# A change to a kernel

A Trainium2 kernel in raw Bass. Each change is traced through the code before it is run; then its result is given, and at the end why.

## The inputs

From the reference program:

~~~python
D_MODEL = 1024
BATCH = 1
SEQ = 2048
DEPTH = 1
POOL_WINDOWS = (2, 4, 8, 16)
POOL_GROUP = D_MODEL // 16
D_A = POOL_GROUP * len(POOL_WINDOWS)
N_HEADS = 8
HEAD_DIM = 64
D_B = N_HEADS * HEAD_DIM
Q_BLOCK = 128
SSM_GROUP = 16
D_C = D_MODEL // 4
SSM_GROUPS = D_C // SSM_GROUP
SSM_STATE = 64
DT_MIN = 0.001
DT_MAX = 0.1
DEEPNORM_ALPHA = (2.0 * DEPTH) ** 0.25
DEEPNORM_BETA = (8.0 * DEPTH) ** -0.25
LN_EPS = 1e-5
N_BRANCHES = 3
IN_SIZES = (D_A, D_A,
            D_B, D_B, D_B,
            N_HEADS,
            D_B,
            D_C, D_C,
            N_BRANCHES * D_MODEL)
IN_SPLITS = tuple(int(v) for v in np.cumsum(IN_SIZES)[:-1])
D_IN = int(sum(IN_SIZES))
F_OFFSET = D_A * 2 + D_B * 3
kernel_name = "hybrid_pool_fox_s5_gated_deepnorm"
~~~

The reference program's inputs, by name, type and shape:

~~~text
x: float32 [1, 2048, 1024]
w_in: float32 [1, 1024, 6152]
b_in: float32 [1, 6152]
pool_w: float32 [1, 4, 64, 64]
pool_scale: float32 [1, 256]
ssm_a_re: float32 [1, 16, 64]
ssm_a_im: float32 [1, 16, 64]
ssm_log_dt: float32 [1, 16]
ssm_b_re: float32 [1, 16, 64, 16]
ssm_b_im: float32 [1, 16, 64, 16]
ssm_c_re: float32 [1, 16, 16, 64]
ssm_c_im: float32 [1, 16, 16, 64]
ssm_d: float32 [1, 256]
w_glu: float32 [1, 256, 256]
b_glu: float32 [1, 256]
w_up_a: float32 [1, 256, 1024]
w_up_b: float32 [1, 512, 1024]
w_up_c: float32 [1, 256, 1024]
w_out: float32 [1, 1024, 1024]
ln_g: float32 [1, 1024]
ln_b: float32 [1, 1024]
~~~

## The kernel

This version passes the check below. Parts that the changes do not touch are left out, as marked.

~~~python
from contextlib import ExitStack
import numpy as np
import concourse.bass as bass
from concourse import mybir
F32 = mybir.dt.float32
F32R = mybir.dt.float32r
BF16 = mybir.dt.bfloat16
ACT = mybir.ActivationFunctionType
ALU = mybir.AluOpType
AX_X = mybir.AxisListType.X
P = 128
D = 1024
S = 2048
KT = D // P
HALF = S // 2
BANK = 512
NCH = HALF // BANK
# ... lines 18 to 22 left out
GROUPS, GC = 16, 16
TAU = 8
# ... lines 25 to 33 left out
PAIR_F = PAIR + HEADS
# ... lines 35 to 51 left out
class Kept:
    def __init__(self, nc, ctx, early_at):
        homes = [nc.sbuf_base + i * KEPT_BYTES for i in range(5)]
        homes.append(homes[4] + 8 * HALF)
        ctx.enter_context(nc.sbuf_tensor("kept", [P, KEPT_BYTES + 2 * HALF + 3 * BANK], F32))
        def at(name, home, shape, dt=F32, skip=0):
            return nc.alloc_sbuf_tensor_at(name, shape, dt, offset=homes[home] + skip)
        def sem(name):
            return ctx.enter_context(nc.semaphore(name))
# ... lines 61 to 81 left out
        self.v_bias = at("v_bias", 5, [P, PAIR_F + PAIR])
# ... lines 83 to 114 left out
        self.g_stored = [sem(f"g_stored{i}") for i in range(NCH)]
        self.last_y_stored, self.passed = sem("last_y_stored"), sem("passed")
        self.gate_loaded = [sem(f"gate_loaded{i}") for i in range(3)]
def stage_project(nc, io, scr, kept, ident, x_hi, x_lo, x_raw, w_pair_hi, w_pair_lo, w_pair_raw):
    with ExitStack() as ctx:
        def sb(name, shape, dt=F32):
            return ctx.enter_context(nc.sbuf_tensor(name, shape, dt))
        def sem(name):
            return ctx.enter_context(nc.semaphore(name))
        vb_lo, vb_raw = low_with_raw(nc, ctx, "vb_lo", [P, KT, PAIR_F])
        vb_at = nc.sbuf_base - 4 * KT * PAIR_F
        vb_hi = sb("vb_hi", [P, KT, PAIR_F], F32R)
# ... lines 127 to 135 left out
        v_out, v_sum, f_tok, v_bias = kept.v_out, kept.v_sum, kept.f_tok, kept.v_bias
# ... lines 137 to 145 left out
        zs_y = zs_flat.rearrange("p (t c) -> p t c", t=TAU)
# ... lines 147 to 151 left out
        m_out = sb("m_out", [P, GROUPS, TAU + 1, GC])
        toep = sb("toep", [P, GROUPS, P])
        kern = nc.alloc_sbuf_tensor_at("kern", [GC, GROUPS, P], F32, offset=vb_at)
        fcum = m_in[0:HEADS].rearrange("p g c -> p (g c)")
        bx, by = kept.bx, kept.by
        cx, cy, bb, bw = (sb(n, [P, GROUPS, GC]) for n in ("cx", "cy", "bb", "bw"))
        dT = sb("dT", [GC, GROUPS])
# ... lines 159 to 161 left out
        pw_r, pw_i, po_r, po_i = (sb(n, [P, GROUPS, TAU + 1]) for n in ("pw_r", "pw_i", "po_r", "po_i"))
        rv_r, rv_i = (sb(n, [P, GROUPS, TAU]) for n in ("rv_r", "rv_i"))
# ... lines 164 to 176 left out
        (x_split_hi, x_split, w_split_hi, w_split, bias_in, zeroed, vb_loaded, vb_high, vb_split, v_bias_in, v_done, v_sums,
         v_high, v_low, v_free, f_copied, consts, pool_w_in,
         tile_done, tile_out, sig_ready, aux_full, aux_free, pool_stored, glu_stored, dve_step, pool_step, x_used,
         disc_act, disc_arg, coefs, in_table, out_table, kern_ready, toep_set,
         pooled, v_ready, zc_out, zc_stored, u_loaded, scanned, glu_in, glu_sig, glu_out, yT_in, gelu_done, f_arg, f_exp, f_ln,
         f_done, f_stored) = (
            sem(n) for n in (
                "x_split_hi", "x_split", "w_split_hi", "w_split", "bias_in", "zeroed", "vb_loaded", "vb_high", "vb_split",
                "v_bias_in", "v_done", "v_sums", "v_high", "v_low", "v_free", "f_copied", "consts",
                "pool_w_in", "tile_done", "tile_out", "sig_ready", "aux_full", "aux_free",
                "pool_stored", "glu_stored", "dve_step", "pool_step", "x_used", "disc_act", "disc_arg", "coefs", "in_table", "out_table", "kern_ready", "toep_set", "pooled",
                "v_ready", "zc_out", "zc_stored", "u_loaded", "scanned", "glu_in", "glu_sig", "glu_out", "yT_in", "gelu_done", "f_arg",
# ... lines 189 to 195 stand in the diff
                at += n
        SMALL = [(are[0:64], io["a_re"]), (are[64:P], io["a_re"]), (aim[0:64], io["a_im"]), (aim[64:P], io["a_im"]),
                 (dt[:], io["log_dt"].partition_broadcast(P)),
                 (bx[0:64], io["b_re"]), (bx[64:P], io["b_im"]), (by[0:64], io["b_im"]), (by[64:P], io["b_re"]),
                 (cx[0:64], io["c_re"]), (cx[64:P], io["c_im"]), (cy[0:64], io["c_im"]), (cy[64:P], io["c_re"]),
# ... lines 201 to 206 stand in the diff
        @block.sync
        def _(sp):
# ... lines 209 to 213 left out
            def load_x():
                for k in range(KT):
                    sp.wait_ge(x_used, k + 1)
                    sp.dma_start(x_raw[:, k, :], io["xT"][k * P:(k + 1) * P, HALF:]).then_inc(x_loaded[k], 16)
            w_rows = io["w_tiles"].rearrange("m p (k c) -> (m p) k c", c=P)
            def row(i):
                return w_rows[i * P:(i + 1) * P]
            def load_first():
# ... lines 222 to 224 left out
                for k in range(1, KT, 2):
                    sp.dma_start(x_raw[:, k, 0:BANK], io["xT"][k * P:(k + 1) * P, 0:BANK]).then_inc(x_loaded[k], 16)
                    if k == 1:
                        sp.dma_start(w_raw[0][:, half:], by_k[:, half:]).then_inc(w_loaded[0], 16)
# ... lines 229 to 237 stand in the diff
                sp.dma_start(scr["vS"][tok:tok + P, part * 2 * PAIR:(part + 1) * 2 * PAIR],
                             v_out[i % 2][:].bitcast(F32).rearrange("p h l d -> p (h l d)")).then_inc(v_stored[i % 2], 16)
            for hf in range(2):
                n0 = hf * T_HALF
                if hf == 0:
                    load_first()
                    load_w(row(1), 1)
                    sp.dma_start(bias[:], io["b_tiles"][:, 0:T_HALF]).then_inc(bias_in, 16)
                    for dst, src in SMALL:
                        sp.dma_start(dst, src).then_inc(consts, 16)
                for i in range(T_V0):
# ... lines 249 to 254 left out
                    if i == T_ZC - 1:
                        sp.wait_ge(zc_stored, 16 * T_ZC * (hf + 1))
                        if hf == 1:
                            sp.wait_ge(glu_out, 2)
# ... lines 259 to 266 stand in the diff
                sp.wait_ge(w_split, n0 + T_SIL0)
                for u in range(2):
                    sp.dma_start(b_raw[u][:], row(T_SIL0 + u)).then_inc(w_loaded[u], 16)
# ... lines 270 to 280 left out
                        sp.wait_ge(tile_done, i * 2 + (n0 + T_SIL0 + u + 1))
                        load_w(w_rows[bass.ds(i * (2 * P) + (T_SIL0 + u + 2) * P, P)], u)
                        store(scr["silT"][bass.ds(i * (2 * P) + u * P, P)], hf, u, i * 2 + (n0 + T_SIL0 + u))
# ... lines 284 to 290 stand in the diff
                        load_w(w_rows[bass.ds(i * (2 * P) + (T_QKV0 + u + 2) * P, P)], u)
                        store(scr["qkvT"][bass.ds(i * (2 * P) + u * P, P)], hf, u, i * 2 + (n0 + T_QKV0 + u))
# ... lines 293 to 302 left out
        def _(act):
# ... lines 304 to 310 left out
            def split_first():
                for k in range(0, KT, 2):
                    act.dma_start(x_raw[:, k, 0:BANK], io["xT"][k * P:(k + 1) * P, 0:BANK]).then_inc(x_loaded[k], 16)
# ... lines 314 to 316 left out
                for c in range(NCH):
# ... lines 318 to 333 left out
            for hf in range(2):
                n0 = hf * T_HALF
                if hf == 0:
                    split_first()
                    split_second()
# ... lines 339 to 344 stand in the diff
                    act.wait_ge(disc_arg, 1)
                    act.activation(mag[:], mag[:], ACT.Exp).then_inc(disc_act, 1)
# ... lines 347 to 349 left out
                act.wait_ge(vb_loaded, 16 * (hf + 1))
                if hf == 1:
                    act.wait_ge(aux_full, uses["v", 1] + 4)
                for k in (slice(0, KT // 2), slice(KT // 2, KT)):
                    act.activation(vb_hi[:, k], vb_raw[:, k], ACT.Copy).then_inc(vb_high, 1)
# ... lines 355 to 373 left out
                with act.Fori(0, T_SIL // 2) as i:
                    for u in range(2):
                        act.wait_ge(tile_done, i * 2 + (n0 + T_SIL0 + u + 1))
                        act.wait_ge(tile_out, i * 2 + (n0 + T_SIL0 + u))
# ... lines 378 to 383 stand in the diff
                if hf == 1:
                    act.wait_ge(f_arg, 1)
# ... lines 386 to 403 left out
        def _(dve):
# ... lines 405 to 409 left out
            def split_w(par, n):
                dve.wait_ge(w_split_hi, n + 1)
                dve.tensor_tensor(w_lo[par][:], w_raw[par][:], w_hi[par][:].bitcast(F32),
                                  ALU.subtract).then_inc(w_split, 1)
            def split_second():
                for w_half, high, n, done in ((slice(0, KT // 2), first_hi, 2, first_split),
                                              (slice(KT // 2, KT), w_split_hi, 2, w_split)):
                    dve.wait_ge(high, n)
                    dve.tensor_tensor(w_lo[1][:, w_half], w_raw[1][:, w_half], w_hi[1][:, w_half].bitcast(F32),
                                      ALU.subtract).then_inc(done, 1)
            def split_first():
                w_half = slice(0, KT // 2)
                dve.wait_ge(first_hi, 1)
                dve.tensor_tensor(w_lo[0][:, w_half], w_raw[0][:, w_half], w_hi[0][:, w_half].bitcast(F32),
                                  ALU.subtract).then_inc(first_split, 1)
                for c in range(NCH):
                    for k in range(KT):
                        cols = slice(c * BANK, (c + 1) * BANK)
                        dve.wait_ge(x_split_hi, c * KT + k + 1)
                        dve.tensor_tensor(x_lo[:, k, cols], x_raw[:, k, cols], x_hi[:, k, cols].bitcast(F32),
                                          ALU.subtract).then_inc(x_split, 1)
                        if c == 0 and k == 1:
                            w_half = slice(KT // 2, KT)
                            dve.wait_ge(w_split_hi, 1)
                            dve.tensor_tensor(w_lo[0][:, w_half], w_raw[0][:, w_half], w_hi[0][:, w_half].bitcast(F32),
                                              ALU.subtract).then_inc(w_split, 1)
            def split_x(ks):
                for k in ks:
                    dve.wait_ge(x_split_hi, NCH * KT + k + 1)
                    dve.tensor_tensor(x_lo[:, k, :], x_raw[:, k, :], x_hi[:, k, :].bitcast(F32),
                                      ALU.subtract).then_inc(x_split, 1)
# ... lines 441 to 444 left out
            def discretise():
# ... lines 446 to 470 left out
                link(tt(t2[:], t2[:], t3[:], ALU.subtract))
# ... lines 472 to 483 left out
            def means(hf, i):
# ... lines 485 to 490 left out
                dve.scalar_tensor_tensor(u[0:64, 16:N], pool_a[0:64, 16:N], 1.0 / WINDOWS[2 * i],
                                         u[0:64, 16:N], ALU.mult, ALU.subtract)
                link(dve.scalar_tensor_tensor(u[64:P, 16:N], pool_b[64:P, 16:N], 1.0 / WINDOWS[2 * i + 1],
                                              u[64:P, 16:N], ALU.mult, ALU.subtract))
            def scan_input(hf, i):
# ... lines 496 to 499 left out
                dve.tensor_scalar(zs[:, i].rearrange("p (t c) -> p t c", t=TAU),
                                  tile_ps[i][:].rearrange("p (c t) -> p t c", t=TAU), bias[:, i:i + 1], None,
# ... lines 502 to 504 left out
            def forget_logits(hf):
                for c in range(NCH):
# ... lines 507 to 509 left out
            def sum_v(hf, i):
# ... lines 511 to 514 left out
                dve.tensor_tensor(v_sum[i % 2][:, 0:width], v_ps(i), v_bias[:, (i // TOK) * PAIR_F:(i // TOK) * PAIR_F + width],
# ... lines 516 to 521 left out
            def low_v(hf, i):
                dve.wait_ge(v_high, 2 * TOK * hf + i + 1)
                dve.tensor_tensor(v_out[i % 2][:, :, 1, :], v_sum[i % 2][:, 0:PAIR].rearrange("p (h d) -> p h d", h=4),
                                  v_out[i % 2][:, :, 0, :].bitcast(F32), ALU.subtract).then_inc(v_low, 1)
            def values(hf):
                n0 = hf * T_HALF
                dve.wait_ge(v_bias_in, 16 * (hf + 1))
                if hf == 1:
                    dve.wait_ge(z_stored[1], 8 * (T_SIL + T_QKV))
                for i in range(2 * TOK):
# ... lines 532 to 534 left out
                    if i in (TOK, TOK + 2):
                        u = (i - TOK) // 2
                        dve.wait_ge(w_split_hi, n0 + T_SIL0 + u + 1)
                        dve.tensor_tensor(b_lo[u][:], b_raw[u][:], b_hi[u][:].bitcast(F32),
                                          ALU.subtract).then_inc(w_split, 1)
                    if i == TOK + 3:
                        forget_logits(hf)
                low_v(hf, 2 * TOK - 1)
            def state_inputs(hf):
                if hf == 0:
                    dve.memset(xs[:, :, 0:1], 0.0)
                    link(dve.memset(xw[:, :, 0:1], 0.0))
                for i in range(4):
                    ps = bank("v", hf, i)
                    src = ps[:].rearrange("p (g c) -> p g c", g=4)
                    g4 = slice(4 * i, 4 * i + 4)
                    dve.tensor_copy(xs[:, g4, 1:CHUNKS + 1], src)
                    dve.tensor_copy(xw[0:64, g4, 1:CHUNKS + 1], src[64:P])
                    dve.tensor_copy(xw[64:P, g4, 1:CHUNKS + 1], src[0:64]).then_inc(aux_free, 1)
                dve.wait_ge(aux_free, uses["v", hf] + 4)
                dve.nop().then_inc(v_ready, 1)
            dve.memset(one[:], 1.0)
            for hf in range(2):
# ... lines 558 to 572 left out
                    scan_input(hf, i)
                    split_w(i, n0 + i + 2)
# ... lines 575 to 586 stand in the diff
                dve.wait_ge(tile_out, n0 + T_SIL0)
                for u in range(2):
# ... lines 589 to 601 left out
                def in_tables():
                    for i in range(4):
                        ps = bank("in_table", 0, i)
                        dve.tensor_copy(m_in[:, 4 * i:4 * i + 4, :].rearrange("p g c -> p (g c)"),
                                        ps[:]).then_inc(aux_free, 1)
                def kernels():
                    for i in range(4):
                        ps = bank("kern", 0, i)
                        dve.tensor_copy(kern[:, 4 * i:4 * i + 4, :], ps[0:GC, :].rearrange("p (g c) -> p g c", g=4)
                                        ).then_inc(aux_free, 1)
                    link(dve.tensor_tensor(bb[0:GC, :, :], ident[0:GC, 0:GC].unsqueeze(1).broadcast_to([GC, GROUPS, GC]),
                                           dT[:].unsqueeze(2).broadcast_to([GC, GROUPS, GC]), ALU.mult))
                    dve.wait_ge(aux_free, uses["kern", 0] + 4)
                    dve.tensor_tensor(kern[:, :, 0:GC], kern[:, :, 0:GC], bb[0:GC, :, :], ALU.add
                                      ).then_inc(kern_ready, 1)
# ... lines 617 to 620 left out
                if hf == 0:
                    in_tables()
# ... lines 623 to 633 stand in the diff
                gated(2, 1)
                gated(3, 0)
# ... lines 636 to 671 left out
                else:
                    dve.wait_ge(f_ln, 1)
                    dve.tensor_tensor(fcum, fcum, zf[:], ALU.subtract).then_inc(f_arg, 1)
# ... lines 675 to 678 left out
                for i in range(4):
                    ps = bank("y", hf, i)
                    dst = zs_y[:, :, 64 * i:64 * i + 64].rearrange("p t (g h) -> p g t h", g=4)
                    dve.tensor_copy(dst, ps[:].rearrange("p (g t h) -> p g t h", g=4, t=TAU)).then_inc(aux_free, 1)
# ... lines 683 to 687 left out
                for i in range(4):
                    ps = bank("yT", hf, i)
                    dst = yT[:, i // 2, :].rearrange("p (c t) -> p t c", t=TAU)[:, 4 * (i % 2):4 * (i % 2) + 4, :]
# ... lines 691 to 711 left out
        def _(pe):
# ... lines 713 to 730 left out
            def project(par, n, new_x=False, halves=False, w_hi=w_hi, w_lo=w_lo, between=None):
# ... lines 732 to 735 left out
                for k in range(KT):
                    if halves and k == KT // 2:
                        pe.wait_ge(w_split, n + 1)
                    if new_x:
                        pe.wait_ge(x_split, NCH * KT + k + 1)
# ... lines 741 to 778 left out
            def values(hf):
                n0 = hf * T_HALF
                pe.wait_ge(vb_split, 2 * hf + 1)
                for i in range(2 * TOK):
# ... lines 783 to 790 left out
                    for k in range(KT):
                        if i == 0 and k == KT // 2:
                            pe.wait_ge(vb_split, 2 * hf + 2)
                        if i < TOK:
                            hi, lo = vb_hi[:, k, :], vb_lo[:, k, :]
# ... lines 796 to 798 left out
                        for j, (x, w) in enumerate(((x_hi, hi), (x_hi, lo), (x_lo, hi))):
# ... lines 800 to 805 left out
            def state_inputs(hf):
                pe.wait_ge(u_loaded, 16 * TAU * (hf + 1))
                if hf == 0:
                    pe.wait_ge(aux_free, uses["in_table", 0] + 4)
                for i in range(4):
                    ps = open_bank("v", hf, i)
                    for g in range(4):
                        last = pe.matmul(ps[:, g * P:(g + 1) * P], m_in[:, 4 * i + g, :], u_sb[:, 4 * i + g, :],
                                         start=True, stop=True)
                    last.then_inc(aux_full, 1)
            for hf in range(2):
# ... lines 817 to 825 left out
                for i in range(T_ZA):
                    pe.wait_ge(tile_out, n0 + i + 1)
                    project(i, n0 + T_ZC + i, between=(lambda: state_inputs(1)) if hf and i else None)
# ... lines 829 to 837 left out
                def gated_tile(i, u):
                    pe.wait_ge(tile_out, i * 2 + (n0 + T_SIL0 + u - 1))
                    project(u, i * 2 + (n0 + T_SIL0 + u))
# ... lines 841 to 849 left out
                def in_tables():
                    pe.wait_ge(in_table, 2)
                    for i in range(4):
                        ps = open_bank("in_table", 0, i)
# ... lines 854 to 856 left out
                def kernels():
                    pe.wait_ge(out_table, 1)
                    for i in range(4):
                        ps = open_bank("kern", 0, i)
                        for g in range(4):
                            last = pe.matmul(ps[0:GC, g * P:(g + 1) * P], bb[:, 4 * i + g, :],
                                             m_out[:, 4 * i + g, 0:TAU, :], start=True, stop=True)
                        last.then_inc(aux_full, 1)
# ... lines 865 to 873 stand in the diff
                gated_tile(3, 0)
                pool_products()
                gated_tile(3, 1)
# ... lines 877 to 899 left out
                pe.wait_ge(toep_set, 16 * TAU)
                for i in range(4):
                    ps = open_bank("y", hf, i)
                    for g in range(4):
                        pe.matmul(ps[:, g * P:(g + 1) * P], xs[:, 4 * i + g, 0:CHUNKS], m_out[:, 4 * i + g, 1:, :],
                                  start=True, stop=False)
                        last = pe.matmul(ps[:, g * P:(g + 1) * P], u_sb[:, 4 * i + g, :], toep[:, 4 * i + g, :],
# ... lines 907 to 926 left out
        def _(pool):
# ... lines 928 to 933 left out
            def over_h(a, n):
                return a.unsqueeze(3).broadcast_to([P, a.shape[1], n, GC])
            def over_t(a, n):
                return a.unsqueeze(2).broadcast_to([P, a.shape[1], n, GC])
            def tables():
# ... lines 939 to 941 left out
                for k in range(TAU):
# ... lines 943 to 954 left out
                link(ts(q_i[:, 0, :], pw_i[:, :, TAU], 1.0, None, ALU.mult))
                for j in range(6):
# ... lines 957 to 960 left out
                    tt(q_r[:, j + 1, :], t0[:], t1[:], ALU.subtract)
                    link(tt(q_i[:, j + 1, :], t2[:], t2[:], ALU.add))
                ts(q_s[:], q_i[:], sgn[:, 0:1], None, ALU.mult)
                for t in range(TAU):
                    ts(rv_r[:, :, t], pw_r[:, :, TAU - 1 - t], 1.0, None, ALU.mult)
                    ts(rv_i[:, :, t], pw_i[:, :, TAU - 1 - t], sgn[:, 0:1], None, ALU.mult)
# ... lines 967 to 969 left out
                r = cr[:].unsqueeze(2).broadcast_to([P, GROUPS, GC])
                i = t0[:].unsqueeze(2).broadcast_to([P, GROUPS, GC])
                h0, h1 = xw[:, :, 0:GC], xw[:, :, GC:2 * GC]
# ... lines 973 to 977 left out
                link(tt(bw[:], bw[:], h1, ALU.subtract))
                win = xs[:, :, 0:P].rearrange("p g (t h) -> p g t h", t=TAU)
                part = xw[:, :, 0:P].rearrange("p g (t h) -> p g t h", t=TAU)
                for g in range(0, GROUPS, 8):
                    g8 = slice(g, g + 8)
                    tt(win[:, g8], over_h(rv_r[:, g8], TAU), over_t(bb[:, g8], TAU), ALU.mult)
                    link(tt(part[:, g8], over_h(rv_i[:, g8], TAU), over_t(bw[:, g8], TAU), ALU.mult))
                    tt(win[:, g8], win[:, g8], part[:, g8], ALU.add).then_inc(in_table, 1)
                pool.wait_ge(in_table, 2)
                for g in range(0, GROUPS, 4):
                    g4 = slice(g, g + 4)
                    part = xw[:].rearrange("p g c -> p (g c)")[:, 0:4 * 9 * GC].rearrange(
                        "p (g t h) -> p g t h", g=4, t=TAU + 1)
                    tt(m_out[:, g4], over_h(po_r[:, g4], TAU + 1), over_t(cx[:, g4], TAU + 1), ALU.mult)
                    link(tt(part, over_h(po_i[:, g4], TAU + 1), over_t(cy[:, g4], TAU + 1), ALU.mult))
                    link(tt(m_out[:, g4], m_out[:, g4], part, ALU.add))
                pool.nop().then_inc(out_table, 1)
            def combine(hf, j, dst, src, n):
# ... lines 996 to 1007 left out
                link(tt(xw[:, :, dst], xw[:, :, dst], t[3], ALU.subtract))
# ... lines 1009 to 1017 left out
            pool.memset(toep[:], 0.0).then_inc(zeroed, 1)
            pool.memset(pool_w[:], 0.0).then_inc(zeroed, 1)
            pool.wait_ge(zeroed, 2)
            for w in range(4):
                a = 64 * (w % 2)
                pool.dma_start(pool_w[a:a + 64, w // 2, a:a + 64], io["pool_w"][w]).then_inc(pool_w_in, 16)
            for hf in range(2):
# ... lines 1025 to 1035 stand in the diff
                    d = 1 << j
                    combine(hf, j, slice(2 * d, CHUNKS + 1, 2 * d), slice(d, CHUNKS + 1 - d, 2 * d), CHUNKS // (2 * d))
                for j in reversed(range(6)):
# ... lines 1039 to 1044 left out
                if hf == 1:
# ... lines 1046 to 1054 left out
                    pool.dma_start(kept.f_row[:], scr["fcum"][0:1].partition_broadcast(P)).then_inc(kept.row_loaded, 16)
# ... lines 1056 to 1061 left out
def fill_plan():
    per_piece = 3 * KT
    total = G_TILES * NCH * per_piece
# ... lines 1065 to 1072 left out
    for t, more in enumerate(FILL_SHORT):
# ... lines 1074 to 1078 left out
    for n, s in enumerate(slots):
        before, done = done, done + counts[s]
        for piece in range(before // per_piece, done // per_piece):
            ends[s].append(piece)
            if piece % NCH == NCH - 1 and piece // NCH + 2 <= G_TILES:
                at = W_SPLIT_AT.get(s[0])
                splits[(at, 0) if at else "end"].append(piece // NCH + 2)
# ... lines 1086 to 1095 left out
def stage_attend(nc, io, scr, kept, ident, mask, x_hi, x_lo, x_raw, gw_hi, gw_lo, gw_raw):
    fill_counts, fill_ends, w_splits = fill_plan()
    with ExitStack() as ctx:
        def sb(name, shape, dt=F32):
            return ctx.enter_context(nc.sbuf_tensor(name, shape, dt))
        def sem(name):
            return ctx.enter_context(nc.semaphore(name))
# ... lines 1103 to 1128 left out
        y_stored, y_free = sem("y_stored"), sem("y_free")
# ... lines 1130 to 1150 left out
        def _(sp):
# ... lines 1152 to 1154 left out
            def store(row, now, m2, c):
                sp.wait_ge(g_ready, m2 + (NCH + 1))
# ... lines 1157 to 1159 left out
            for c in range(NCH):
                sp.sem_inc(g_stored[c], 16)
            sp.dma_start(g_bias[:], io["b_tiles"][:, T_HALF:T_HALF + T_GATE]).then_inc(gb_loaded, 16)
            sp.sem_inc(gw_loaded[0], 16)
            load_w((T_HALF + 1) * P, 1)
            for phase in range(2):
                now = (1 - phase) * HALF
                m0 = phase * T_GATE
                with sp.Fori(0, T_GATE // 2 - 1) as i:
                    for u in range(2):
                        for c in range(NCH):
# ... lines 1171 to 1173 left out
                if phase == 1:
                    sp.wait_ge(t_full, (HEADS - 1) * PT_USES + 3)
                    sp.wait_ge(y_stored, 16 * ((HEADS - 1) * 9 + 2))
                    load_inv(sp, kept, scr, 0)
                    for i in range(EARLY):
                        sp.dma_start(kept.early_raw[:, i].rearrange("p k c -> p (k c)"), io["w_up"][i]
                                     ).then_inc(early_loaded, 16)
                for u in range(2):
                    for c in range(NCH):
                        if phase == 0 and u == 1:
                            sp.wait_ge(x_lo_used, NCH * T_GATE - NCH + c + 1)
                            for k in range(0, KT, 2):
                                rows = io["xT"][k * P:(k + 2) * P].rearrange("(k p) t -> p k t", p=P)
                                sp.dma_start(x_raw[:, k:k + 2, c * BANK:(c + 1) * BANK],
                                             rows[:, :, c * BANK:(c + 1) * BANK]).then_inc(x2_loaded[c][k // 2], 16)
                        if phase == 1 and u == 1 and c == 0:
                            sp.wait_ge(x_lo_used, 2 * NCH * T_GATE - NCH + 1)
                            load_wo(sp, kept, io["w_out"], 0)
                        if phase == 1 and u == 0 and c == 1:
# ... lines 1193 to 1200 left out
                            sp.wait_ge(t_full, (HEADS - 1) * PT_USES + pieces_to(Q_TILES - 2) + 2)
# ... lines 1202 to 1209 left out
                    if phase == 1 and u == 0:
                        for i in range(LATE):
                            sp.dma_start(kept.late_raw[:, i].rearrange("p k c -> p (k c)"), io["w_up"][EARLY + i]
                                         ).then_inc(kept.late_loaded, 16)
                        sp.wait_ge(g_done, 2 * NCH * T_GATE - NCH)
                        for i, place in enumerate(kept.free_raw):
                            sp.dma_start(place[:].rearrange("p k c -> p (k c)"), io["w_up"][EARLY + LATE + i]
# ... lines 1217 to 1221 left out
        def _(pool):
# ... lines 1223 to 1228 left out
            def load_f(h):
                pool.dma_start(f_row[:], scr["fcum"][bass.ds(h, 1)].partition_broadcast(P)).then_inc(f_loaded, 16)
            def stored(n):
                pool.wait_ge(y_stored, n)
                pool.sem_inc(y_free, 1)
# ... lines 1234 to 1237 left out
                stored(h9 * 16 + 16 * (p + 1 + more))
            def store_inv(h9, row, tiles, n):
# ... lines 1240 to 1246 stand in the diff
            for u in range(2):
                pool.wait_ge(kept.z_stored[u], 8 * 2 * (T_SIL + T_QKV))
# ... lines 1249 to 1264 left out
        def phases(eng, begin, body):
            begin()
            with eng.Fori(0, PHASE_HEADS - 1) as i:
                body(lambda k, c: i * k + c, lambda k, c: i * k + c)
            body(lambda k, c: (PHASE_HEADS - 1) * k + c, lambda k, c: (PHASE_HEADS - 1) * k + c, turn=True)
            with eng.Fori(0, PHASE_HEADS - 1) as i:
# ... lines 1271 to 1273 left out
        def _(act):
# ... lines 1275 to 1277 left out
            def gates(at, in_phase, slot, last=False):
                for j in splits(slot, last):
                    split_w(at, j)
                for piece in fill_ends[slot]:
                    j, c = divmod(piece, NCH)
                    act.wait_ge(g_done, at(G_TILES * NCH, piece + 1))
                    act.wait_ge(g_stored[c], at(G_TILES * 16, 16 * (j + 1)))
                    act.sem_inc(passed)
# ... lines 1286 to 1297 left out
            def begin():
                split_kq(64)
                act.sem_inc(gw_split_hi, 1)
# ... lines 1301 to 1303 left out
            def high_x(c):
                act.wait_ge(g_done, NCH * T_GATE - NCH + c + 1)
# ... lines 1306 to 1309 left out
            def body(at, in_phase, last=False, turn=False):
# ... lines 1311 to 1319 left out
                for t in range(Q_TILES):
# ... lines 1321 to 1325 left out
                    for j, (n, k0, keys) in enumerate(pieces(t)):
                        if j:
                            gates(at, in_phase, (t, j), last)
                        act.wait_ge(t_full, at(PT_USES, n + 3))
                        act.activation(pt_hi[:, k0 // P:(k0 + keys) // P, (t % 2) * P:(t % 2 + 1) * P],
                                       t_ps[n % 2][:, 0:keys].rearrange("p (k q) -> p k q", q=P),
                                       ACT.Copy).then_inc(t_hi, 1)
# ... lines 1333 to 1353 left out
        def _(dve):
            def split_w(at, j):
                dve.wait_ge(gw_split_hi, at(G_TILES, j + 1))
                dve.tensor_tensor(gw_lo[j % 2][:], gw_raw[j % 2][:], gw_hi[j % 2][:].bitcast(F32),
                                  ALU.subtract).then_inc(gw_split, 1)
            def logits(at, t):
                if t:
                    dve.wait_ge(s_free, at(S_PIECES, pieces_to(t - 1)))
                    dve.sem_inc(passed)
                dve.tensor_tensor(f_last[:], f_row[:, t * P:(t + 1) * P], mask[:], ALU.subtract).then_inc(f_masked, 1)
                for j, (n, k0, keys) in enumerate(pieces(t)):
                    dve.wait_ge(s_full, at(S_PIECES, n + 1))
                    if t >= 2 and j == 0:
                        dve.wait_ge(t_full, at(PT_USES, pieces_to(t - 2) + 2))
                    dve.sem_inc(passed)
# ... lines 1369 to 1373 left out
                    else:
# ... lines 1375 to 1378 left out
                        dve.sem_inc(passed)
# ... lines 1380 to 1384 left out
            def output(at, p, last):
                dve.wait_ge(o_low_ready, at(8, p + 1))
                dve.wait_ge(y_free, at(9, p + (2 if last and p >= 3 else 1)))
                dve.sem_inc(passed)
                dve.tensor_tensor(y_out[p % 2], o_ps[0:HD, 0, :], o_low[:], ALU.add).then_inc(y_ready, 1)
                if last and p == 0:
                    dve.wait_ge(y_free, at(9, 2))
                if p == 7 or (last and p == 0):
                    dve.tensor_copy(inv_row, o_ps[0:Q_TILES, 1, 0:P]).then_inc(y_ready, 1)
            def low_wu(i):
                dve.wait_ge(kept.wu_high, i + 1)
                dve.tensor_tensor(kept.early_lo[i][:], kept.early_raw[:, i],
                                  kept.wu_hi[:, KT - 1 - i].bitcast(F32), ALU.subtract).then_inc(kept.wu_split, 1)
            def split_kq(n2):
                dve.wait_ge(k_hi, n2 - 1)
                dve.tensor_tensor(k_ll[:], k_ll[:].bitcast(F32), k_hh[:].bitcast(F32),
                                  ALU.subtract).then_inc(kq_low, 1)
                dve.wait_ge(k_hi, n2)
                dve.scalar_tensor_tensor(q_st[HD:P], q_st[HD:P].bitcast(F32), HD ** -0.5, q_tmp[HD:P].bitcast(F32),
                                         ALU.mult, ALU.subtract).then_inc(kq_low, 1)
            def begin():
                dve.sem_inc(gw_split, 1)
# ... lines 1407 to 1409 left out
            def low_x(c):
                for k in range(KT):
                    cols = slice(c * BANK, (c + 1) * BANK)
                    dve.wait_ge(x2_hi, c * KT + k + 1)
                    dve.tensor_tensor(x_lo[:, k, cols], x_raw[:, k, cols], x_hi[:, k, cols].bitcast(F32),
                                      ALU.subtract).then_inc(x2_split, 1)
            def body(at, in_phase, last=False, turn=False):
# ... lines 1417 to 1420 left out
                for t in range(Q_TILES):
# ... lines 1422 to 1430 left out
                    for n, k0, keys in pieces(t):
                        dve.wait_ge(t_hi, at(PT_USES, n + 3))
                        part = (slice(None), slice(k0 // P, (k0 + keys) // P), slice((t % 2) * P, (t % 2 + 1) * P))
                        dve.tensor_tensor(pt_lo[part], t_ps[n % 2][:, 0:keys].rearrange("p (k q) -> p k q", q=P),
                                          pt_hi[part].bitcast(F32), ALU.subtract).then_inc(t_lo, 1)
# ... lines 1436 to 1453 left out
        def _(pe):
# ... lines 1455 to 1462 left out
            def turn(at, t, fill):
                pe.wait_ge(p_ready, at(Q_TILES, t + 1))
                for j, (n, k0, keys) in enumerate(pieces(t)):
                    if j:
                        fill((t, j))
                    pe.wait_ge(t_lo, at(PT_USES, n + 1))
# ... lines 1469 to 1471 left out
                    last.then_inc(t_full, 1)
            def values(at, p, final):
                pe.wait_ge(t_lo, at(PT_USES, pieces_to(2 * p + 1) + 2))
# ... lines 1475 to 1479 left out
                for k in range(last_key + 1):
                    q = slice(P, 2 * P) if k == last_key else slice(0, 2 * P)
                    for j, pt in enumerate((pt_hi, pt_lo)):
                        mm = pe.matmul(o_ps[:, 0, q], v_st[:, k, :], pt[:, k, q], start=(k == 0 and j == 0),
                                       stop=(k == last_key and j == 1))
                if p == 7 or (final and p == 0):
                    pe.wait_ge(inv_ready, at(1, 2 if final and p else 1))
                    pe.sem_inc(passed)
                    mm = pe.transpose(o_ps[0:Q_TILES, 1, 0:P], row_inv[:, 0:Q_TILES], ident[:])
                mm.then_inc(o_full, 1)
            def head(at, phase, final=False):
                    filled = [0]
                    def fill(slot):
                        for _ in range(fill_counts[slot]):
                            piece, r = divmod(filled[0], 3 * KT)
                            j, c = divmod(piece, NCH)
# ... lines 1496 to 1502 left out
                            if r == 0:
                                if c == 0:
                                    pe.wait_ge(gw_split, at(G_TILES, j + 1))
                                pe.wait_ge(g_ready, at(G_TILES * NCH, piece + 1))
# ... lines 1507 to 1529 left out
                        turn(at, t, fill)
                    fill("end")
# ... lines 1532 to 1539 stand in the diff
            head(lambda k, c: (HEADS - 1) * k + c, 1, True)
            pe.wait_ge(s_free, HEADS * S_PIECES)
# ... lines 1542 to 1545 left out
def load_wo(eng, kept, w_out, half, pairs=range(KT // 2)):
    cols = slice(half * BANK, (half + 1) * BANK)
    for k in (2 * p for p in pairs):
        eng.dma_start(kept.wo_raw[:, k:k + 2, cols], w_out[:, k:k + 2, cols]).then_inc(kept.wo_loaded[k // 2], 16)
# ... lines 1550 to 1555 left out
def load_inv(eng, kept, scr, b):
    rows = scr["invT"].rearrange("(k p) t -> p k t", p=P)
    for half in range(2):
        k = slice(2 * half, 2 * half + 2)
        eng.dma_start(kept.y_lo[:, 2 + 2 * half:4 + 2 * half].bitcast(F32),
                      rows[:, k, bass.ds(b * BLOCK, BLOCK)]).then_inc(kept.mix_loaded[1], 16)
Y_ORDER = (0, 3, 1, 2)
def split_y(dve, kept, b, first=False, between=None):
# ... lines 1564 to 1576 left out
    def finish(g):
        dve.wait_ge(kept.y_high, b * YG + (order.index(g) + 1))
        dve.tensor_tensor(group(kept.y_lo, g), kept.mix[g][:], group(kept.y_hi, g).bitcast(F32),
                          ALU.subtract).then_inc(kept.y_split, 1)
# ... lines 1581 to 1604 left out
def stage_merge(nc, io, scr, kept, out):
    with ExitStack() as ctx:
        def sb(name, shape, dt=F32):
            return ctx.enter_context(nc.sbuf_tensor(name, shape, dt))
        def sem(name):
            return ctx.enter_context(nc.semaphore(name))
# ... lines 1611 to 1657 left out
        def _(sp):
# ... lines 1659 to 1669 left out
            sp.dma_start(wu_raw[KT - 1].rearrange("p k c -> p (k c)"), io["w_up"][KT - 1]).then_inc(wu_loaded, 16)
# ... lines 1671 to 1744 left out
        def _(dve):
            def low(dst, src, hi, done):
                dve.tensor_tensor(dst, src, hi.bitcast(F32), ALU.subtract).then_inc(done, 1)
# ... lines 1748 to 1753 left out
            def split_m(b, first, d):
                dve.wait_ge(m_high, b * KT + (d + 1))
                dve.scalar_tensor_tensor(m_lo[:, d], gate_of(first, d)[:, 0], 0.5, m_hi[:, d].bitcast(F32), ALU.mult,
                                         ALU.subtract).then_inc(m_split, 1)
# ... lines 1758 to 1762 left out
            def moments(b, m):
# ... lines 1764 to 1769 left out
                dve.sem_inc(kept.passed)
# ... lines 1771 to 1902 left out
        def _(pool):
            def load_x(b, m):
                pool.dma_start(x_t[m][:], io["x_tok"][bass.ds(b * BLOCK + m * P, P)]).then_inc(xt_loaded[m], 16)
# ... lines 1906 to 1932 left out
            pool.dma_start(ln_g[:], io["ln_g"].partition_broadcast(P)).then_inc(ln_loaded, 16)
            pool.dma_start(ln_b[:], io["ln_b"].partition_broadcast(P)).then_inc(ln_loaded, 16)
# ... lines 1935 to 1950 left out
def hybrid_trunk(nc, io, out, stages=3):
# ... lines 1952 to 2000 left out
def kernel(**inputs):
# ... lines 2002 to 2005 left out
    io = {n: nc.dram_tensor(f"in_{n}", a.shape, F32, kind="ExternalInput").ap() for n, a in arrays.items()}
# ... lines 2007 to 2010 left out
~~~

## The check

Each version is built for the chip and then run in the instruction-level simulator with its race detector on. The run must end, and the outputs must be finite and agree with the reference within bounds. A version can fail by a data race, a semaphore race, a deadlock, NaN or inf, wrong values, a read of memory that it has not written, or a refusal by the build. The simulator fills memory that was never written with NaN and refuses most reads of bytes that still belong to an earlier tile.

## Change 1, to the kernel above

~~~diff
--- before.py
+++ after.py
@@ -189,7 +189,7 @@
                 "f_exp", "f_ln", "f_done", "f_stored"))
         uses, at = {}, 0
         for hf in range(2):
-            first = (("f", NCH), ("in_table", 4), ("kern", 4), ("v", 4), ("pool", 4))
+            first = (("f", NCH), ("in_table", 4), ("v", 4), ("kern", 4), ("pool", 4))
             second = (("v", 4), ("f", NCH), ("pool", 4))
             for name, n in (*(second if hf else first), ("y", 4), ("yT", 4), ("glu", 4)):
                 uses[name, hf] = at
@@ -201,6 +201,9 @@
                  (dT[:], io["d_skip"]), (pool_s[:], io["pool_scale"]), (pool_edge[:], io["pool_edge"]),
                  (glu_w[:], io["w_glu"]), (glu_b[:], io["b_glu"])]
         n_consts = 16 * len(SMALL)
+        def load_values(eng):
+            eng.dma_start(vb_raw[:].rearrange("p k c -> p (k c)"), io["w_vf"]).then_inc(vb_loaded, 16)
+            eng.dma_start(v_bias[:], io["b_v"].partition_broadcast(P)).then_inc(v_bias_in, 16)
         def v_ps(i):
             return tile_ps[(i // 2) % 2][:, (i % 2) * BANK:(i % 2) * BANK + (PAIR if i >= TOK else PAIR_F)]
         block = ctx.enter_context(nc.Block())
@@ -229,9 +232,6 @@
                 for k in range(0, KT, 2):
                     rows = io["xT"][k * P:(k + 2) * P].rearrange("(k p) t -> p k t", p=P)
                     sp.dma_start(x_raw[:, k:k + 2, BANK:HALF], rows[:, :, BANK:HALF]).then_inc(x_late[k // 2], 16)
-            def load_values():
-                sp.dma_start(vb_raw[:].rearrange("p k c -> p (k c)"), io["w_vf"]).then_inc(vb_loaded, 16)
-                sp.dma_start(v_bias[:], io["b_v"].partition_broadcast(P)).then_inc(v_bias_in, 16)
             def store_v(hf, i):
                 sp.wait_ge(v_low, 2 * TOK * hf + i + 1)
                 tok, part = hf * HALF + (i % TOK) * P, i // TOK
@@ -259,8 +259,6 @@
                         chunks = scr["zcT"].rearrange("(g h) (f t c) -> f t h g c", h=GC, f=2, t=TAU)
                         for t in range(TAU):
                             sp.dma_start(u_sb[GC * t:GC * (t + 1)], chunks[hf, t]).then_inc(u_loaded, 16)
-                        if hf == 0:
-                            load_values()
                 for i in range(TOK - 1):
                     store_v(hf, i)
                 sp.wait_ge(v_done, 2 * TOK * hf + TOK)
@@ -284,7 +282,7 @@
                 if hf == 0:
                     sp.wait_ge(tile_out, T_SIL0 + T_SIL)
                     sp.wait_ge(toep_set, 16 * TAU)
-                    load_values()
+                    load_values(sp)
                 with sp.Fori(0, T_QKV // 2 - 1) as i:
                     for u in range(2):
                         sp.wait_ge(tile_done, i * 2 + (n0 + T_QKV0 + u + 1))
@@ -339,6 +337,8 @@
                     act.wait_ge(bias_in, 16)
                 for i in range(2):
                     split_w(i, 8 * n0 + 32)
+                    if hf == 0 and i == 0:
+                        load_values(act)
                 if hf == 0:
                     act.wait_ge(consts, n_consts)
                     act.activation(dt[:], dt[:], ACT.Exp).then_inc(disc_act, 1)
@@ -378,6 +378,12 @@
                         act.activation(sig[:], tile_ps[u][:], ACT.Sigmoid,
                                        bias=bias[:, bass.ds(i * 2 + (T_SIL0 + u), 1)]).then_inc(sig_ready, 1)
                         split_w(u, i * 16 + (8 * (n0 + T_SIL0) + 32))
+                if hf == 0:
+                    act.wait_ge(kern_ready, 1)
+                    act.wait_ge(zeroed, 2)
+                    for s in range(TAU):
+                        act.dma_start(toep[GC * s:GC * (s + 1), :, GC * s:P],
+                                      kern[:, :, 0:P - GC * s]).then_inc(toep_set, 16)
                 with act.Fori(0, T_QKV // 2 - 2) as i:
                     for u in range(2):
                         split_w(u, i * 16 + (8 * (n0 + T_QKV0) + 32))
@@ -575,12 +581,12 @@
                 if hf == 0:
                     discretise()
                 pooling_input(0)
+                for n, k in enumerate((slice(0, KT // 2), slice(KT // 2, KT))):
+                    dve.wait_ge(vb_high, 2 * hf + n + 1)
+                    dve.tensor_tensor(vb_lo[:, k], vb_raw[:, k], vb_hi[:, k].bitcast(F32), ALU.subtract).then_inc(vb_split, 1)
                 split_w(0, n0 + 4)
                 if hf == 1:
                     state_inputs(1)
-                for n, k in enumerate((slice(0, KT // 2), slice(KT // 2, KT))):
-                    dve.wait_ge(vb_high, 2 * hf + n + 1)
-                    dve.tensor_tensor(vb_lo[:, k], vb_raw[:, k], vb_hi[:, k].bitcast(F32), ALU.subtract).then_inc(vb_split, 1)
                 pooling_input(1)
                 split_w(1, n0 + 5)
                 values(hf)
@@ -623,11 +629,11 @@
                 short_sums(1)
                 gated(1, 0)
                 if hf == 0:
-                    kernels()
+                    state_inputs(0)
                 long_sums()
                 gated(1, 1)
                 if hf == 0:
-                    state_inputs(0)
+                    kernels()
                 means(hf, 1)
                 dve.nop().then_inc(pooled, 1)
                 gated(2, 0)
@@ -865,9 +871,9 @@
                 if hf == 0:
                     in_tables()
                     gated_tile(1, 0)
+                    state_inputs(0)
+                    gated_tile(1, 1)
                     kernels()
-                    gated_tile(1, 1)
-                    state_inputs(0)
                     gated_tiles(2, 3)
                 else:
                     gated_tiles(1, 3)
@@ -1025,11 +1031,6 @@
                 now = slice(hf * HALF, (hf + 1) * HALF)
                 if hf == 0:
                     tables()
-                    pool.wait_ge(kern_ready, 1)
-                    pool.wait_ge(zeroed, 1)
-                    for s in range(TAU):
-                        pool.dma_start(toep[GC * s:GC * (s + 1), :, GC * s:P],
-                                       kern[:, :, 0:P - GC * s]).then_inc(toep_set, 16)
                 pool.wait_ge(v_ready, hf + 1)
                 combine(hf, 0, slice(1, 2), slice(0, 1), 1)
                 for j in range(7):
@@ -1240,7 +1241,8 @@
                 pool.wait_ge(y_ready, h9 + n)
                 pool.dma_start(spread(scr, row, 0, tiles), over_rows(inv_row[0:tiles])).then_inc(y_stored, 16)
                 stored(h9 * 16 + 16 * n)
-            pool.sem_inc(y_free, 2)
+            for turned in (t_full, t_hi, t_lo, y_free):
+                pool.sem_inc(turned, 2)
             for u in range(2):
                 pool.wait_ge(kept.v_stored[u], 2 * 16 * TOK)
             load_v(0)
@@ -1532,8 +1534,6 @@
                     values(at, 7, final)
                     fill("tail")
             pe.sem_inc(g_ready, NCH)
-            for turned in (t_full, t_hi, t_lo):
-                pe.sem_inc(turned, 2)
             for phase in range(2):
                 with pe.Fori(0, PHASE_HEADS - phase) as i:
                     head(lambda k, c: i * k + (c + phase * PHASE_HEADS * k), phase)
~~~

### Trace

**Step 1. Hunks in order.**
- `uses` table: in half 0, "v" now precedes "kern". This touches `aux_full`/`aux_free` numbers and aux PSUM banks.
- `load_values(eng)` becomes shared. It writes `vb_raw` and `v_bias`, and increments `vb_loaded` and `v_bias_in`.
- SP loses the local definition and the first call. The second call becomes `load_values(sp)`.
- ACT issues the first load after its first `split_w` of half 0.
- ACT gains the eight `toep` DMAs, with waits on `kern_ready` 1 and `zeroed` 2, and increments of `toep_set`.
- DVE: the `vb_lo` split moves ahead of `split_w(0, n0 + 4)` and `state_inputs(1)`.
- DVE and PE: `kernels()` and `state_inputs(0)` swap places.
- Pool: the `toep` DMAs and their waits go.
- Attend stage: the start-up increments of `t_full`, `t_hi` and `t_lo` by 2 move from PE to Pool, beside `y_free`.

**Step 2. Aux numbering.** In half 0 "f" takes 0 to 3, "in_table" 4 to 7, "v" 8 to 11, "kern" 12 to 15 and "pool" 16 to 19, if NCH is 1024/512 = 2 then each number from "in_table" on is two lower: 2, 6, 10, 14. The second set is the right one, since NCH = 2. PE opens in_table, v, kern, pool, and DVE drains in_table, v, kern. Both follow the table. The `kernels()` wait `aux_free >= uses["kern", 0] + 4` = 14 then counts the v releases as already done. The numbering holds.

**Step 3. First load on ACT.** `vb_raw` has no producer before it. ACT later waits `vb_loaded >= 16` and DVE waits `v_bias_in >= 16`. The second load stays behind `toep_set >= 128`, so the `kern` bytes, which sit at `vb_at`, are read before they are overwritten. What else shares the `v_bias` bytes is in left-out lines. No fault is visible here.

**Step 4. `toep` DMAs on ACT.** Could ACT stop the engines it waits for? It reaches `kern_ready` only after the whole SIL loop, so every sigmoid of that loop in half 0 is issued. `kernels()` on DVE comes after `gated(1, 1)`, and on PE after `gated_tile(1, 1)`; neither needs a QKV split. `tables()` on Pool no longer stands before any DMA. So `kern_ready` comes. `zeroed` reaches 2 from the two memsets, and the wait for the full 2 covers them. PE waits `toep_set >= 16 * TAU`. This closes.

**Step 5. The `vb_lo` split before `state_inputs(1)`.** In half 1, ACT waits `aux_full >= uses["v", 1] + 4` before raising `vb_high`, and DVE now waits for `vb_high` before it frees any v bank. PE must therefore fill four v banks with none freed. `tile_ps` is two tiles of two banks, which leaves four of the eight PSUM banks for aux. With four aux banks, PE fills all four once the earlier uses are drained. The definition of the aux banks is left out, so this rests on that count; nothing printed shows a cycle.

**Step 6. PE side of `state_inputs(0)` moved ahead of `kernels`.** It waits `u_loaded >= 128` and `aux_free >= uses["in_table", 0] + 4`, that is 6. It reads `m_in`, which DVE's `in_tables()` wrote with those four increments, and `u_sb`. Its reads are covered. It holds no wait on `out_table`; the only printed PE wait on it is `pe.wait_ge(out_table, 1)` in `kernels()`, which now comes after.

**Step 7. DVE side of `state_inputs(0)`.** It writes `dve.memset(xs[:, :, 0:1], 0.0)`, `link(dve.memset(xw[:, :, 0:1], 0.0))`, then for i = 0 copies into `xs[:, 0:4, 1:CHUNKS + 1]` and `xw[0:64, 0:4, ...]`, `xw[64:P, 0:4, ...]`, and likewise to i = 3. Who else uses `xs` and `xw` at that time?

Pool's `tables()` uses both as scratch. The in-table phase writes `win = xs[:, :, 0:P]...` and `part = xw[:, :, 0:P]...`, and ends with two increments of `in_table`. PE's transposes read `xs` after `in_table >= 2`, and DVE drains those before it gets here, so `xs` is safe.

For `xw` Pool goes on. After `pool.wait_ge(in_table, 2)` the loop over g = 0, 4, 8, 12 takes `part = xw[:].rearrange("p g c -> p (g c)")[:, 0:4 * 9 * GC]`, 576 elements from the start of each partition. It writes them with `link(tt(part, over_h(po_i[:, g4], TAU + 1), ...))` and reads them with `link(tt(m_out[:, g4], m_out[:, g4], part, ALU.add))`. The release is `pool.nop().then_inc(out_table, 1)` after g = 12.

Rows of `xw` are CHUNKS + 1 = 129 elements long, as 128 columns are copied per group. The 576 elements cover groups 0 to 3 fully and 60 elements of group 4. The memset hits elements 0, 129, 258, 387 and 516; the i = 0 copies hit all the rest of groups 0 to 3, and i = 1 hits group 4. The overlap is complete.

**Step 8. Is there any order between them?** In the old order DVE ran `kernels()` first. Its `bank("kern", 0, i)` needs PE's kern matmuls, which wait `out_table >= 1`, so Pool had finished with `xw`. That path served `state_inputs(0)` too. Now the path to the DVE writes is: `in_table` 2, PE in-table matmuls, DVE `in_tables()`, `short_sums(1)` and `gated(1, 0)`, PE v matmuls, DVE writes. The memsets do not even wait for a v bank. The gated tile runs through PE, ACT's `sig_ready` and DVE, with no printed Pool increment after `in_table`. `u_loaded` comes from SP, fed by DVE. Nothing printed leads from Pool's out-table loop to DVE before these writes.

The engines run independently, and only a semaphore would order them. Twelve Pool operations of 576 elements per partition remain after `in_table` 2, so an actual overlap is also plausible. If it happens, `m_out` takes state values in its add, or Pool overwrites `xw` state that `combine` later reads. The bodies of `short_sums` and `gated` are left out; their names and uses give no reason for an `out_table` wait.

**Step 9. Other users of the swapped tables.** `kernels()` still waits for `out_table` through PE before it reads `bb` and `m_out`; its write of `bb[0:GC]` follows PE's kern reads through `aux_full`. The fault is confined to `xw`.

**Step 10. Start-up increments on Pool.** Could PE's own `t_full` increments be counted before Pool's? PE's turn 0 waits `t_lo >= 1`, which only Pool's increment can supply at first, since DVE's `t_lo` needs `t_hi >= 3`, and ACT's `t_hi` needs `t_full >= 3`. Pool's order is `t_full`, `t_hi`, `t_lo`, `y_free`. So PE's first matmul into `t_ps` follows all three. ACT then sees 2 + 1 = 3. Pool makes them before its `v_stored` waits, so there is no cycle. This closes.

**Step 11. Weighing.** The `xw` fault is found by tracking order alone and holds whatever the timing; it is met in the first stage, half 0. The bank count in step 5 is unproven and comes later. The forecast is a data race between Pool's out-table scratch in `xw` and DVE's `state_inputs(0)`. Wrong values would be only its consequence.

Verdict before the run: it fails with a data race (chance of passing: 7 in 100).

### Result

The version failed with a data race.

~~~text
RaceCondition: Single-core race (core 0)
WRITE(xw_77) without proper synchronization with prior op READ(xw_77) which is Pool instruction #142, but this WRITE is only synchronized with Pool instructions through #130.
Prior Instruction I-4776 :  PL TensorTensor wait:S[pool_step]>=44 out=[dt.float32@m_out_set+1728:[[2304, 128], [1, 576]]] in=[dt.float32@m_out_set+1728:[[2304, 128], [1, 576]], dt.float32@xw_77_set:[[2064, 128], [1, 576]]] op=AluOpType.add  update:S[pool_step]++1
Current Instruction I-1160 : DVE Memset out=[dt.float32@xw_77_set:[[2064, 128], [129, 16]]] mode=Const constant=0  update:S[dve_step]++1
~~~

## Trying a fix

Steps 7 and 8 found this: the `dve.memset(xw[:, :, 0:1], 0.0)` (I-1160) is ordered only through Pool #130, while Pool's `m_out` add #142 (I-4776) still reads 576 elements of `xw_77`. DVE itself must wait for `out_table` before writing, since the memset waits for no bank.

~~~diff
--- before.py
+++ after.py
@@ -549,4 +549,5 @@
             def state_inputs(hf):
                 if hf == 0:
+                    dve.wait_ge(out_table, 1)
                     dve.memset(xs[:, :, 0:1], 0.0)
                     link(dve.memset(xw[:, :, 0:1], 0.0))
~~~

`out_table` rises once, after the last `link` of the table loop, so both the memset and the copies follow every Pool use of `xw` as scratch. The old DVE order met the same dependency through `kernels()`, so a cycle is unlikely. The risk is a second fault: `v_ready` now precedes `kern_ready`, and the temporaries of `combine` are not printed and might share bytes that the kernel tables still use. That risk is moderate. Chance of passing: 77 in 100.

The patched version passed the check.

The run confirms that with `dve.wait_ge(out_table, 1)` the check finds no fault; the patched version was not run on a chip. The patch cures the race and keeps the whole change. It also holds back the DVE writes to `xs`, which the printed out-table loop does not touch; the `xw` writes have to follow that loop in any case. "DVE itself must wait" is too strong: a PE wait would serve if the `xw` memset moved behind the first v bank. The `combine` risk was a guess at left-out lines.

## Why change 1 failed

The deciding rule is from the overview of the Trainium skill: engines run in parallel and only semaphores order them. Before the change `kernels()` carried that order: PE waited for `out_table` before the kern matmuls, and DVE drained those before `state_inputs(0)`.

On a chip the edge also relies on `link` making the nop wait for the last add; its body is left out, and the PSUM page of the Trainium skill warns that a nop's increment alone is no completion signal. A chip would be exposed to the unrepaired race too (not run): zeros or state values could enter `m_out`, or scratch overwrite the state.

The trace in hindsight. Steps 7 and 8 decided it. Their numbers recount: 129-element rows, 516 + 60 = 576, and twelve remaining operations.

Step 2 opens with false ranges, ""f" takes 0 to 3" up to ""pool" 16 to 19"; with NCH = 2 they are 0 to 1, 2 to 5, 6 to 9, 10 to 13 and 14 to 17, as the same step then corrects.

Step 4 says that `tables()` "no longer stands before any DMA". That is too wide: Pool's printed load of `kept.f_row` in half 1 still comes after it. Only the `toep` DMAs left Pool, and the step's conclusion does not need more.

Step 5 rested on a guess at the aux banks, and steps 3 and 8 on left-out lines. The patched version keeps those changes and passes, so the check sees no fault in the early load, the `toep` DMAs, the `vb_lo` split or the moved increments, though none of them was run alone.

To carry over. When two blocks are swapped, list the waits that the first one supplied to the second, those passed on through another engine included. Here the scratch use of `xw` on Pool was covered only by PE's `out_table` wait in `kernels()`, which reached DVE through the kern banks, and that block moved later.
